# Hybrid recurrent and gated-linear-attention layer with top-8 mixture of experts

A Trainium2 kernel in raw Bass, and a series of changes to it. Each change is traced through the code, then its result is given.

The kernel runs one layer over 512 tokens: a mixing phase with a gated linear recurrence and chunked gated linear attention, then a router, a shared expert and 128 routed experts. In the mixing phase PE works through a fixed list of jobs on eight PSUM banks; `job_done` announces each product, and `act_emptied` or `dve_emptied` tells PE that a bank is free. The expert phase places its buffers on bytes that the mixing phase released and loops over up to 159 blocks of 128 rows, three per trip, skipping blocks whose `live_of` is 0. For each block DVE finds the row numbers, Pool gathers the rows, PE, ACT and DVE compute the expert with weights that SP loads into three slots, and Pool scatter-adds the result into `sum_dram`. In this phase the engines are ordered by explicit semaphores whose counts are functions of the block number.

## The inputs

The reference program's inputs, by name, type and shape:

~~~text
x: float32 [1, 512, 1024]
c: float32 [1, 1024]
ada_w: float32 [1, 1024, 6144]
ada_b: float32 [1, 6144]
norm1_g: float32 [1, 1024]
w_in: float32 [1, 1024, 7184]
conv_w: float32 [1, 4, 1024]
conv_b: float32 [1, 1024]
rg_wa: float32 [1, 8, 128, 128]
rg_ba: float32 [1, 1024]
rg_wx: float32 [1, 8, 128, 128]
rg_bx: float32 [1, 1024]
rg_lambda: float32 [1, 1024]
gla_w_up: float32 [1, 16, 512]
gla_b_up: float32 [1, 512]
gla_norm_g: float32 [1, 4, 256]
w_branch_a: float32 [1, 1024, 1024]
w_branch_b: float32 [1, 1024, 1024]
w_out: float32 [1, 1024, 1024]
norm2_g: float32 [1, 1024]
router_w: float32 [1, 1024, 128]
router_b: float32 [1, 128]
exp_w_gu: float32 [1, 128, 1024, 512]
exp_w_down: float32 [1, 128, 256, 1024]
shared_w_gu: float32 [1, 1024, 512]
shared_w_down: float32 [1, 256, 1024]
final_g: float32 [1024]
~~~

## The kernel

This version passes the check below. Parts that the changes do not touch are left out, as marked.

~~~python
from contextlib import ExitStack
import concourse.bass as bass
from concourse import mybir
ALU = mybir.AluOpType
ACT = mybir.ActivationFunctionType
F32 = mybir.dt.float32
BF16 = mybir.dt.bfloat16
U32 = mybir.dt.uint32
AX_X = mybir.AxisListType.X
P = 128
T = 512
TT = T // P
D = 1024
KT = D // P
NC = 512
CHUNK = 64
NCHUNK = T // CHUNK
HEADS = 4
DK = 128
DV = 256
RANK = 16
RNN_BLOCKS = 8
CONV_W = 4
RG_C = 8.0
EPS = 1e-6
E = 128
TOP_K = 8
DE = 256
MOE_BLOCKS = (T * TOP_K - E) // P + E
UNROLL = 3
assert MOE_BLOCKS % UNROLL == 0
TABLE = MOE_BLOCKS + UNROLL
ROUTED_SCALE = 2.5
BANKS = 8
W_RX, W_RG, W_Q, W_K, W_V, W_OG, W_LR, W_GA, W_GB = 0, 1024, 2048, 2560, 3072, 4096, 5120, 5136, 6160
def plan():
# ... lines 37 to 39 left out
    jobs += [("lr", "act")]
    jobs += [(("gate", t), "dve") for t in range(TT)]
    jobs += [(("v", n, t), "act") for n in range(2) for t in range(TT)]
    jobs += [(("rem", t), "act") for t in range(TT)]
# ... lines 44 to 54 left out
    for n in range(2):
        jobs += [(("rx", j), "dve") for j in range(4 * n, 4 * n + 4)]
        jobs += [((g, j), "act") for j in range(4 * n, 4 * n + 4) for g in ("ra", "ri")]
        jobs += [(("ada", c), "dve") for c in range(4 + 4 * n, 8 + 4 * n)]
    for gate, y in (("gb", "yb"), ("ga", "ya")):
        for n in range(2):
            jobs += [((gate, j), "act") for j in range(4 * n, 4 * n + 4)]
            jobs += [((y, j), "dve") for j in range(4 * n, 4 * n + 4)]
    jobs += [(("out", n, t), "dve") for n in range(2) for t in range(TT)]
    jobs += [(("u2T", t, g), "act") for t in range(TT) for g in range(2)]
    jobs += [(("router", t), "act") for t in range(TT)]
    jobs += [(("sgu", t), "dve") for t in range(TT)]
    jobs += [("count", "dve"), ("pos", "dve"), ("bstart_col", "dve"), ("bstart_row", "dve"), ("table", "dve")]
    jobs += [(("shT", t), "act") for t in range(TT)]
    jobs += [(("sdown", n, t), "act") for n in range(2) for t in range(TT)]
    return jobs
def layer_program(nc, x, c, ada_w, ada_b, norm1_g, w_in, conv_w, conv_b, rg_wa, rg_ba, rg_wx, rg_bx,
# ... lines 72 to 74 left out
    J = {name: n for n, (name, _) in enumerate(jobs)}
    emptied_by = [engine for _, engine in jobs]
    emptied_n = [emptied_by[:n + 1].count(emptied_by[n]) for n in range(len(jobs))]
    with ExitStack() as ctx:
        def sb(name, shape, dt=F32, where=ctx):
            return where.enter_context(nc.sbuf_tensor(name, shape, dt))
        def sem(name):
            return ctx.enter_context(nc.semaphore(name))
        psum = ctx.enter_context(nc.psum_tensor("psum", [P, BANKS, NC], F32))
        u2_dram = nc.dram_tensor("u2_rows", (T, D), F32, kind="Internal").ap()
        sum_dram = nc.dram_tensor("expert_sum", (T + P, D), F32, kind="Internal").ap()
        x_tok = sb("x_tok", [P, TT, D])
        ident = sb("ident", [P, P])
        ones = sb("ones", [P, P])
        tri = sb("tri", [P, P], BF16)
        ones_b = sb("ones_b", [P, P], BF16)
        iota_row = sb("iota_row", [P, P])
        block_start = sb("block_start", [P, TABLE])
        eps = sb("eps", [P, 1])
        step_word = sb("step_word", [1, 1])
        dummy_row = sb("dummy_row", [P, 1])
        stat = sb("stat", [P, 8])
        rstd = sb("rstd", [P, 8])
        mods = sb("mods", [P, 8, NC])
        g2_row = mods[:, 6:8, :].rearrange("p a b -> p (a b)")
        ring = sb("ring", [P, 2, KT, NC])
        row_a = sb("row_a", [P, D])
        tmp_tok = sb("tmp_tok", [P, 2, D])
        mix = ExitStack()
        uT = sb("uT", [P, KT, T], F32, mix)
        oT = sb("oT", [P, KT, T], F32, mix)
        hgT = sb("hgT", [P, KT, T], F32, mix)
        v_tok = sb("v_tok", [P, TT, D], F32, mix)
        mT = v_tok[:, :, :].rearrange("p t (a n) -> p (t a) n", a=2)
        er = sb("er", [P, TT, NC], F32, mix)
# ... lines 110 to 129 left out
        CW, CB, BA, BX, LAM, GN = 0, 32, 40, 48, 56, 64
        mix.close()
        moe = ExitStack()
        w_gu = sb("w_gu", [P, UNROLL, KT, 2 * DE], F32, moe)
        w_dn = sb("w_dn", [P, UNROLL, 2, D], F32, moe)
        u2T = sb("u2T", [P, KT, T], F32, moe)
        xg = sb("xg", [P, UNROLL, D], F32, moe)
        xT = sb("xT", [P, KT, P], F32, moe)
        y_rows = sb("y_rows", [P, D], F32, moe)
# ... lines 139 to 151 left out
        expert_of = sb("expert_of", [1, TABLE], U32, moe)
        live_of = sb("live_of", [1, TABLE], U32, moe)
        pick = scores[:, 0:2].bitcast(BF16).rearrange("p a (b n) -> p (a b) n", b=2)
        pick_cols = sb("pick_cols", [P, TT, 5], BF16, moe)
        tok_cols = sb("tok_cols", [P, TT, 2], F32, moe)
        got = sb("got", [P, 8], F32, moe)
        row_idx = sb("row_idx", [P, UNROLL, 1], U32, moe)
        row_w = sb("row_w", [P, UNROLL], F32, moe)
        gate_h = sel[:, 0:2].rearrange("p a n -> p (a n)")
        h_tok = sel[:, 2:4].rearrange("p a n -> p (a n)")
# ... lines 162 to 169 left out
        dve_own = sem("dve_own")
        pool_own = sem("pool_own")
        consts_ready = sem("consts_ready")
        x_in = sem("x_in")
# ... lines 174 to 178 left out
        c_rep_ready = sem("c_rep_ready")
        sums1, sums2, sums3 = [sem(f"sums{i}") for i in (1, 2, 3)]
        roots1, roots2, roots3 = [sem(f"roots{i}") for i in (1, 2, 3)]
        u_ready = sem("u_ready")
# ... lines 183 to 197 left out
        m_ready = sem("m_ready")
        h_res = sem("h_res")
        n2_in = sem("n2_in")
        u2_ready = sem("u2_ready")
# ... lines 202 to 207 left out
        over_ready = sem("over_ready")
        tables_ready = sem("tables_ready")
        sgate_ready = sem("sgate_ready")
        sh_ready = sem("sh_ready")
        xg_zero = sem("xg_zero")
        w_loaded = [sem(f"w_loaded{s}") for s in range(UNROLL)]
        pick_ready = sem("pick_ready")
        idx_psum = sem("idx_psum")
        idx_ready = sem("idx_ready")
        gathered = [sem(f"gathered{s}") for s in range(UNROLL)]
        xT_psum = sem("xT_psum")
        xT_ready = sem("xT_ready")
        gu_done = sem("gu_done")
        silu_done = sem("silu_done")
        h_ready = sem("h_ready")
        hT_psum = sem("hT_psum")
        hT_ready = sem("hT_ready")
        y_psum = sem("y_psum")
        y_ready = sem("y_ready")
        scattered = sem("scattered")
        experts_done = sem("experts_done")
        found = sem("found")
        step_done = sem("step_done")
        sum_started = sem("sum_started")
        h2_res = sem("h2_res")
        sum_in = sem("sum_in")
        out_ready = sem("out_ready")
        stored = sem("stored")
        def bank(name):
            return psum[:, J[name] % BANKS, :]
        def wait_job(eng, name):
            eng.wait_ge(job_done, J[name] + 1)
        def wait_emptied(eng, name):
            n = J[name]
            eng.wait_ge(act_emptied if emptied_by[n] == "act" else dve_emptied, emptied_n[n])
        class Own:
            def __init__(self, eng, s):
                self.eng, self.s, self.n = eng, s, 0
            def __call__(self, ins):
                self.n += 1
                ins.then_inc(self.s, 1)
            def settle(self):
                self.eng.wait_ge(self.s, self.n)
# ... lines 251 to 258 left out
        for n in range(2):
            chunks += [(("rx", n), k_major(wl)[:, :, W_RX + n * NC:W_RX + (n + 1) * NC], ("rx", 4 * n + 3))]
            chunks += [(("ada", i), k_major(ada_w[0])[:, :, i * NC:(i + 1) * NC], ("ada", i)) for i in range(4 + 4 * n, 8 + 4 * n)]
        for gate, y, col, w in (("gb", "yb", W_GB, w_branch_b), ("ga", "ya", W_GA, w_branch_a)):
            for n in range(2):
                chunks += [((gate, n), k_major(wl)[:, :, col + n * NC:col + (n + 1) * NC], (gate, 4 * n + 3)),
                           ((y, n), k_major(w[0])[:, :, n * NC:(n + 1) * NC], (y, 4 * n + 3))]
        chunks += [(("out", n), k_major(w_out[0])[:, :, n * NC:(n + 1) * NC], ("out", n, TT - 1)) for n in range(2)]
        chunks += [("sgu", k_major(shared_w_gu[0]), ("sgu", TT - 1))]
        chunks += [("sdown", shared_w_down[0].rearrange("(j p) n -> p j n", p=P), ("sdown", 1, TT - 1))]
        C = {name: n for n, (name, _, _) in enumerate(chunks)}
        def chunk(name):
            return ring[:, C[name] % 2]
        def wait_chunk(eng, name):
            eng.wait_ge(chunk_in[C[name] % 2], 16 * (C[name] // 2 + 1))
# ... lines 274 to 278 left out
        x_rows = x[0].rearrange("(t p) d -> p t d", p=P)
        SMALL = 7
        GU, HT, IDX, Y0 = 2, 3, 4, 5
        moe_bank = lambda n: psum[:, n, :]
        block = ctx.enter_context(nc.Block())
        @block.sync
        def _(sp):
            for n, (name, src, _) in enumerate(chunks):
                if n >= 2:
                    wait_job(sp, chunks[n - 2][2])
                dst = sdown_w if name == "sdown" else ring[:, n % 2]
                sp.dma_start(dst, src).then_inc(chunk_in[n % 2], 16)
            wait_job(sp, ("out", 1, TT - 1))
            wait_emptied(sp, ("out", 1, TT - 1))
            sp.wait_ge(tables_ready, 1)
            def load_expert(b, s, done=None):
                live = sp.value_load(live_of[0:1, bass.ds(b, 1)], min_val=0, max_val=1)
                with sp.If(live > 0):
                    e = sp.value_load(expert_of[0:1, bass.ds(b, 1)], min_val=0, max_val=E - 1)
                    if done is not None:
                        sp.wait_ge(y_psum, done)
                    sp.dma_start(w_gu[:, s], expert_gu[bass.ds(e, 1)].rearrange("o p k f -> p (o k) f")).then_inc(w_loaded[s], 16)
                    sp.dma_start(w_dn[:, s], expert_dn[bass.ds(e, 1)].rearrange("o p j n -> p (o j) n")).then_inc(w_loaded[s], 16)
            for b in range(UNROLL):
                load_expert(b, b)
            with sp.Fori(0, MOE_BLOCKS // UNROLL) as i:
                for s in range(UNROLL):
                    b = i * UNROLL + s
                    load_expert(b + UNROLL, s, 2 * b + 2)
            sp.wait_ge(experts_done, 1)
            sp.dma_start(sum_tok, sum_dram[0:T].rearrange("(t p) d -> p t d", p=P)).then_inc(sum_in, 16)
            for t in range(TT):
                sp.wait_ge(out_ready, t + 1)
                sp.dma_start(out[0].rearrange("(t p) d -> p t d", p=P)[:, t], x_tok[:, t]).then_inc(stored, 16)
            sp.wait_ge(stored, 16 * TT)
        @block.gpsimd
        def _(pool):
            count = Own(pool, pool_own)
            def own(ins):
                count(ins)
                count.settle()
            own(pool.memset(ident[:], 0.0))
            own(pool.memset(ones[:], 1.0))
            own(pool.memset(ones_b[:], 1.0))
            own(pool.memset(later[:], 1.0))
            own(pool.memset(tri[:], 1.0))
            own(pool.memset(in_chunk[:], 0.0))
            own(pool.memset(eps[:], EPS))
            own(pool.memset(lrT, 1.0))
            own(pool.affine_select(ident[:], ident[:], [[-1, P]], ALU.not_equal, 1.0, base=0, channel_multiplier=1))
            own(pool.affine_select(later[:], later[:], [[-1, P]], ALU.is_gt, 0.0, base=0, channel_multiplier=1))
            own(pool.affine_select(tri[:], tri[:], [[1, P]], ALU.is_gt, 0.0, base=0, channel_multiplier=-1))
            own(pool.memset(in_chunk[0:CHUNK, 0:1], 1.0))
            own(pool.memset(in_chunk[CHUNK:P, 1:2], 1.0))
            own(pool.iota(iota_row[:], [[1, P]], base=0, channel_multiplier=0, allow_small_or_imprecise_dtypes=True))
            own(pool.iota(block_start[:], [[P, TABLE]], base=0, channel_multiplier=0, allow_small_or_imprecise_dtypes=True))
            own(pool.iota(dummy_row[:], [[0, 1]], base=T + 1, channel_multiplier=1, allow_small_or_imprecise_dtypes=True))
            own(pool.memset(later[CHUNK:P, 0:CHUNK], 0.0))
            pool.nop().then_inc(consts_ready, 1)
            pool.wait_ge(c_ready, 1)
            for k in range(KT):
                own(pool.tensor_scalar(c_rep[:, k], ones[:], c_col[:, k:k + 1], None, ALU.mult))
            pool.nop().then_inc(c_rep_ready, 1)
            wait_job(pool, ("out", 1, TT - 1))
            pool.memset(xg[:], 0.0).then_inc(xg_zero, 1)
            own(pool.iota(tok_cols[:, :, 0:1], [[0, TT], [0, 1]], base=1, channel_multiplier=1, allow_small_or_imprecise_dtypes=True))
            own(pool.iota(tok_cols[:, :, 1:2], [[P, TT], [0, 1]], base=0, channel_multiplier=0, allow_small_or_imprecise_dtypes=True))
            pool.nop().then_inc(xg_zero, 1)
            for t in range(2):
                pool.wait_ge(u2_out[t % 2], 32)
            pool.wait_ge(sum_started, 32)
            pool.wait_ge(tables_ready, 1)
            def step(n):
                if not isinstance(n, int) or n > 0:
                    pool.wait_ge(step_done, n)
                pool.tensor_tensor(step_word[:], ones[0:1, 0:1], ones[0:1, 0:1], ALU.mult).then_inc(step_done, 1)
            def gather(b, s, n):
                pool.wait_ge(idx_ready, b + 1)
                step(n)
                pool.indirect_dma_start(xg[:, s], None, u2_dram, bass.IndirectOffsetOnAxis(row_idx[:, s], 0),
                                        bounds_check=T - 1, oob_is_err=False).then_inc(gathered[s], 16)
            gather(0, 0, 0)
            gather(1, 1, 1)
            with pool.Fori(0, MOE_BLOCKS // UNROLL) as i:
                for s in range(UNROLL):
                    b = i * UNROLL + s
                    live = pool.value_load(live_of[0:1, bass.ds(b, 1)], min_val=0, max_val=1)
                    with pool.If(live > 0):
                        pool.wait_ge(xT_psum, 2 * b + 2)
                        gather(b + 2, (s + 2) % UNROLL, 3 * b + 2)
                        pool.wait_ge(y_ready, 2 * b + 2)
                        step(3 * b + 3)
                        pool.indirect_dma_start(sum_dram, bass.IndirectOffsetOnAxis(row_idx[:, s], 0), y_rows[:], None,
                                                compute_op=ALU.add, bounds_check=T + P - 1, oob_is_err=True).then_inc(scattered, 16)
                        pool.wait_ge(scattered, 16 * b + 16)
                        step(3 * b + 4)
            pool.nop().then_inc(experts_done, 1)
        @block.scalar
        def _(act):
            own = Own(act, act_own)
            act.dma_start(x_tok[:], x_rows).then_inc(x_in, 16)
            act.dma_start(c_col[:], c.rearrange("o (k p) -> p (o k)", p=P), allow_slow_non_contiguous=True).then_inc(small_in, 16)
            act.dma_start(vec_rows[CW:CW + 32, :], conv_w[0].rearrange("j (k p) -> (j k) p", p=P)).then_inc(rows_in, 16)
            for at, v in ((CB, conv_b), (BA, rg_ba), (BX, rg_bx), (LAM, rg_lambda)):
                act.dma_start(vec_rows[at:at + 8, :], v.rearrange("o (k p) -> (o k) p", p=P)).then_inc(rows_in, 16)
            act.dma_start(vec_rows[GN:GN + 8, :], gla_norm_g[0].rearrange("h (k p) -> (h k) p", p=P)).then_inc(rows_in, 16)
            act.dma_start(row_a[:], norm1_g.broadcast_to([P, D])).then_inc(small_in, 16)
            act.dma_start(sh1sc1[:].rearrange("p a n -> p (a n)"), ada_b[:, 0:4 * NC].broadcast_to([P, 4 * NC])).then_inc(small_in, 16)
            act.dma_start(mods[:].rearrange("p a n -> p (a n)"), ada_b[:, 4 * NC:12 * NC].broadcast_to([P, 8 * NC])).then_inc(small_in, 16)
            act.dma_start(wlr[:], k_major(wl)[:, :, W_LR:W_LR + RANK]).then_inc(small_in, 16)
            act.dma_start(wup[0:RANK, :], gla_w_up[0]).then_inc(small_in, 16)
            act.dma_start(wup[RANK:RANK + 1, :], gla_b_up).then_inc(small_in, 16)
            act.dma_start(gate_w[:, 0], rg_wa[0].rearrange("j p n -> p j n")).then_inc(gates_in, 16)
            act.dma_start(gate_w[:, 1], rg_wx[0].rearrange("j p n -> p j n")).then_inc(gates_in, 16)
            act.wait_ge(small_in, 16 * SMALL)
            act.activation(c_col[:], c_col[:], ACT.Silu).then_inc(c_ready, 1)
            act.wait_ge(x_in, 16)
            for t in range(TT):
                if t:
                    act.wait_ge(sums1, t)
                act.activation(tmp_tok[:, 0], x_tok[:, t], ACT.Square, accum_out=stat[:, t:t + 1]).then_inc(sums1, 1)
            act.wait_ge(sums1, TT)
            act.wait_ge(consts_ready, 1)
            act.activation(rstd[:, 0:TT], stat[:, 0:TT], ACT.Sqrt, bias=eps[:], scale=1.0 / D).then_inc(roots1, 1)
            for t in range(TT):
                for g in range(2):
                    wait_job(act, ("uT", t, g))
                    act.activation(uT[:, 4 * g:4 * g + 4, t * P:(t + 1) * P], bank(("uT", t, g)).rearrange("p (k n) -> p k n", k=4), ACT.Copy).then_inc(act_emptied, 1)
            wait_job(act, "lr")
            act.activation(lrT[0:RANK, :], bank("lr")[0:RANK, :], ACT.Copy).then_inc(act_emptied, 1)
            for t in range(TT):
                wait_emptied(act, ("gate", t))
                own(act.activation(er[:, t], la[:, t], ACT.Abs))
                own.settle()
                own(act.activation(er[:, t], er[:, t], ACT.Exp, scale=-1.0))
                own.settle()
                act.activation(er[:, t], er[:, t], ACT.Ln, bias=1.0).then_inc(log_ready, 1)
            wait_emptied(act, "vectors")
            own(act.activation(sp4[:, 0:8], vec[:, LAM:LAM + 8], ACT.Abs))
            own.settle()
            own(act.activation(sp4[:, 0:8], sp4[:, 0:8], ACT.Exp, scale=-1.0))
            own.settle()
            act.activation(sp4[:, 0:8], sp4[:, 0:8], ACT.Ln, bias=1.0).then_inc(sp_ready, 1)
            for n in range(2):
                for t in range(TT):
                    wait_job(act, ("v", n, t))
                    act.activation(v_tok[:, t, n * NC:(n + 1) * NC], bank(("v", n, t)), ACT.Copy).then_inc(act_emptied, 1)
# ... lines 426 to 458 left out
            for n in range(2):
# ... lines 460 to 471 left out
                for q in range(4):
                    j = 4 * n + q
                    act.wait_ge(ri_ready, j + 1)
                    wait_emptied(act, ("ra", j))
                    act.activation(tmpT[:, q], tau[:, q], ACT.Sqrt).then_inc(sqrt_ready, 1)
            for gate, y in (("gb", "yb"), ("ga", "ya")):
                for j in range(KT):
                    wait_job(act, (gate, j))
                    if gate == "gb" and j < 4:
                        act.wait_ge(rg_done, KT)
                    elif j >= 4:
                        wait_emptied(act, (y, j - 4))
                    else:
                        wait_emptied(act, ("yb", j + 4))
                    act.activation(tmpT[:, j % 4], bank((gate, j)), ACT.Sigmoid).then_inc(act_emptied, 1)
            act.dma_start(row_a[:], norm2_g.broadcast_to([P, D])).then_inc(n2_in, 16)
            act.wait_ge(h_res, TT)
            act.dma_start(router[:], k_major(router_w[0])).then_inc(router_in, 16)
            act.dma_start(bias_row[:], router_b.broadcast_to([P, E])).then_inc(router_in, 16)
            for t in range(TT):
                act.wait_ge(h_res, TT + t + 1)
                act.activation(xT[:].rearrange("p k n -> p (k n)"), x_tok[:, t], ACT.Square, accum_out=stat[:, 4 + t:5 + t]).then_inc(sums2, 1)
                act.wait_ge(sums2, t + 1)
                act.activation(rstd[:, 4 + t:5 + t], stat[:, 4 + t:5 + t], ACT.Sqrt, bias=eps[:], scale=1.0 / D).then_inc(roots2, 1)
            for t in range(TT):
                act.wait_ge(u2_ready, t + 1)
                act.dma_start(u2_dram.rearrange("(t p) d -> p t d", p=P)[:, t], tmp_tok[:, t % 2]).then_inc(u2_out[t % 2], 16)
                for g in range(2):
                    wait_job(act, ("u2T", t, g))
                    act.activation(u2T[:, 4 * g:4 * g + 4, t * P:(t + 1) * P], bank(("u2T", t, g)).rearrange("p (k n) -> p k n", k=4), ACT.Copy).then_inc(act_emptied, 1)
            for t in range(TT):
                wait_job(act, ("router", t))
# ... lines 504 to 521 left out
            def turned_rows(n):
                for g in range(2):
                    act.wait_ge(xT_psum, 2 * n + 1 + g)
                    act.activation(xT[:, 4 * g:4 * g + 4], moe_bank(g).rearrange("p (k n) -> p k n", k=4), ACT.Copy).then_inc(xT_ready, 1)
            turned_rows(0)
            act.wait_ge(tables_ready, 1)
            with act.Fori(0, MOE_BLOCKS // UNROLL) as i:
                for s in range(UNROLL):
                    b = i * UNROLL + s
                    live = act.value_load(live_of[0:1, bass.ds(b, 1)], min_val=0, max_val=1)
                    with act.If(live > 0):
                        act.wait_ge(gu_done, b + 1)
                        act.wait_ge(h_ready, b)
# ... lines 535 to 538 left out
                        for g in range(2):
                            act.wait_ge(y_psum, 2 * b + 1 + g)
                            act.activation(y_rows[:, g * NC:(g + 1) * NC], moe_bank(Y0 + g), ACT.Copy, scale=row_w[:, s:s + 1]).then_inc(y_ready, 1)
            for t in range(TT):
# ... lines 543 to 547 left out
        def _(dve):
            own = Own(dve, dve_own)
            tt, ts, stt = dve.tensor_tensor, dve.tensor_scalar, dve.scalar_tensor_tensor
            wait_job(dve, "vectors")
# ... lines 552 to 568 left out
            for t in range(TT):
                wait_job(dve, ("gate", t))
                dve.tensor_copy(la[:, t], bank(("gate", t))).then_inc(dve_emptied, 1)
            for t in range(TT):
                dve.wait_ge(log_ready, t + 1)
# ... lines 574 to 576 left out
            own.settle()
            ts(sp4[:, 8:16], sp4[:, 0:8], -RG_C / 2, None, ALU.mult).then_inc(sp_ready, 1)
            for t in range(TT):
                wait_job(dve, ("k", t))
# ... lines 581 to 583 left out
            for n in range(NCHUNK):
# ... lines 585 to 588 left out
                for g in range(2):
                    wait_job(dve, ("kv", n, g))
                    for h in range(2 * g, 2 * g + 2):
                        kv = bank(("kv", n, g))[:, (h % 2) * DV:(h % 2 + 1) * DV]
                        if n == 0:
                            ins = dve.tensor_copy(state[:, 0, h], kv)
                        else:
                            ins = stt(state[:, n % 2, h], state[:, (n - 1) % 2, h], decay[:, h, n:n + 1], kv, ALU.mult, ALU.add)
                        if h % 2 == 0:
                            own(ins)
                    ins.then_inc(dve_emptied, 1)
            for j in range(KT):
                h = j // 2
# ... lines 602 to 610 left out
            for n in range(2):
                for q in range(4):
# ... lines 613 to 617 left out
                    for d in range(1, CONV_W):
                        own.settle()
                        ins = stt(xr[:, q, d:T], rx[:, 0:T - d], tap(d), xr[:, q, d:T], ALU.mult, ALU.add)
                        if d < CONV_W - 1:
                            own(ins)
                    ins.then_inc(dve_emptied, 1)
                for q in range(4):
                    j = 4 * n + q
# ... lines 626 to 628 left out
                for q in range(4):
                    j = 4 * n + q
                    dve.wait_ge(sqrt_ready, j + 1)
                    own(ts(t1, tau[:, q], 1.0, None, ALU.add))
                    own.settle()
                    own(dve.reciprocal(t1, t1))
# ... lines 635 to 660 left out
            for n in range(2):
                for t in range(TT):
                    wait_job(dve, ("out", n, t))
                    if n or t:
                        dve.wait_ge(h_res, TT * n + t)
                    tt(t1, bank(("out", n, t)), mods[:, n], ALU.mult).then_inc(dve_emptied, 1)
                    wait_emptied(dve, ("out", n, t))
                    tt(x_tok[:, t, n * NC:(n + 1) * NC], x_tok[:, t, n * NC:(n + 1) * NC], t1, ALU.add).then_inc(h_res, 1)
            dve.wait_ge(n2_in, 16)
            own(stt(row_a[:], mods[:, 4:6].rearrange("p a n -> p (a n)"), 1.0, row_a[:], ALU.add, ALU.mult))
# ... lines 671 to 707 left out
            for t in range(TT):
                wait_job(dve, ("sgu", t))
                dve.wait_ge(sgate_ready, t + 1)
                tt(sh_tok[:, t], sgate, bank(("sgu", t))[:, DE:2 * DE], ALU.mult).then_inc(dve_emptied, 1)
            wait_job(dve, "count")
            dve.tensor_copy(n_col[:, 0:1], bank("count")[:, 0:1]).then_inc(dve_emptied, 1)
            wait_emptied(dve, "count")
            own(ts(n_col[:, 4:8], block_start[:, 0:TT], n_col[:, 0:1], None, ALU.is_lt))
            own.settle()
            own(dve.tensor_reduce(n_col[:, 1:2], n_col[:, 4:8], AX_X, ALU.add))
            own.settle()
            ts(nb_rep[:], ones_b[:], n_col[:, 1:2], None, ALU.mult).then_inc(nb_ready, 1)
            wait_job(dve, "pos")
            dve.tensor_copy(slot[:].rearrange("p t e -> p (t e)"), bank("pos")).then_inc(dve_emptied, 1)
            wait_job(dve, "bstart_col")
            tt(n_col[:, 3:4], bank("bstart_col")[:, 0:1], n_col[:, 1:2], ALU.add).then_inc(dve_emptied, 1)
            wait_emptied(dve, "bstart_col")
            own(ts(n_col[:, 3:4], n_col[:, 3:4], float(P), None, ALU.mult))
            own.settle()
            wait_job(dve, "bstart_row")
            ts(sel[:, 0], bank("bstart_row")[:, 0:E], float(P), 1.0, ALU.mult, ALU.add).then_inc(dve_emptied, 1)
            wait_emptied(dve, "bstart_row")
            ts(over[:], block_start[:], n_col[:, 3:4], None, ALU.is_ge).then_inc(over_ready, 1)
            for t in range(TT):
                own(tt(slot[:, t], slot[:, t], sel[:, 0], ALU.add))
            own.settle()
            own(tt(slot[:], slot[:], mask[:], ALU.mult))
            own.settle()
            own(ts(slot[:], slot[:], -1.0, None, ALU.add))
            wait_job(dve, "table")
            own(ts(live_of[0:1, :], bank("table")[0:1, 0:TABLE], float(E), None, ALU.is_lt))
            ts(expert_of[0:1, :], bank("table")[0:1, 0:TABLE], float(E - 1), None, ALU.min).then_inc(dve_emptied, 1)
            wait_emptied(dve, "table")
            dve.wait_ge(xg_zero, 2)
            own(dve.tensor_copy(pick_cols[:, :, 0:2], tok_cols[:]))
            own.settle()
            dve.nop().then_inc(tables_ready, 1)
            def pick_rows(n):
                e = dve.value_load(expert_of[0:1, bass.ds(n, 1)], min_val=0, max_val=E - 1)
                dve.wait_ge(idx_psum, n)
                for t in range(TT):
                    own_loop = ts(pick[:, t], iota_row[:], block_start[:, bass.ds(n, 1)], slot[:, t, bass.ds(e, 1)], ALU.add, ALU.is_equal)
                    own_loop.then_inc(pick_ready, 1)
                dve.tensor_copy(pick_cols[:, :, 2:5], w3[:, :, bass.ds(e, 1), :].rearrange("p t o w -> p t (o w)")).then_inc(pick_ready, 1)
            def find_rows(n, s):
                dve.wait_ge(idx_psum, n + 1)
                dve.tensor_copy(got[:, 0:5], moe_bank(IDX)[:, 0:5]).then_inc(found, 1)
                dve.wait_ge(found, 4 * n + 1)
                stt(got[:, 5:6], got[:, 0:1], -1.0, got[:, 1:2], ALU.add, ALU.add).then_inc(found, 1)
                dve.wait_ge(found, 4 * n + 2)
                stt(got[:, 6:7], got[:, 5:6], 0.0, dummy_row[:], ALU.is_lt, ALU.mult).then_inc(found, 1)
                stt(row_w[:, s:s + 1], got[:, 2:3], got[:, 3:4], got[:, 4:5], ALU.add, ALU.add).then_inc(found, 1)
                dve.wait_ge(found, 4 * n + 4)
                tt(row_idx[:, s], got[:, 5:6], got[:, 6:7], ALU.add).then_inc(idx_ready, 1)
            for n in range(2):
                pick_rows(n)
                find_rows(n, n)
            with dve.Fori(0, MOE_BLOCKS // UNROLL) as i:
                for s in range(UNROLL):
                    b = i * UNROLL + s
                    live = dve.value_load(live_of[0:1, bass.ds(b, 1)], min_val=0, max_val=1)
                    with dve.If(live > 0):
                        dve.wait_ge(silu_done, b + 1)
                        dve.wait_ge(hT_psum, b)
                        tt(h_tok, gate_h, moe_bank(GU)[:, DE:2 * DE], ALU.mult).then_inc(h_ready, 1)
                        pick_rows(b + 2)
                        dve.wait_ge(hT_psum, b + 1)
                        dve.wait_ge(y_psum, 2 * b)
                        dve.tensor_copy(hT, moe_bank(HT)[:, 0:2 * P].rearrange("p (j n) -> p j n", j=2)).then_inc(hT_ready, 1)
                        dve.wait_ge(scattered, 16 * b)
                        find_rows(b + 2, (s + 2) % UNROLL)
            dve.wait_ge(sum_in, 16)
            for t in range(TT):
# ... lines 781 to 791 left out
        def _(pe):
            def start_job(name):
                n = J[name]
                if n >= BANKS:
                    wait_emptied(pe, jobs[n - BANKS][0])
            def end_job(ins):
                ins.then_inc(job_done, 1)
            def product(name, lhs, rhs, dst=None, tiles=KT):
                start_job(name)
                dst = bank(name) if dst is None else dst
                for k in range(tiles):
                    mm = pe.matmul(dst, lhs(k), rhs(k), start=(k == 0), stop=(k == tiles - 1))
                end_job(mm)
            def turn(name, src, tiles):
                start_job(name)
                for i, k in enumerate(tiles):
                    mm = pe.transpose(bank(name)[:, i * P:(i + 1) * P], src(k), ident[:])
                end_job(mm)
            def feature_major(name, j, weights, acts):
                product(name, lambda k: weights[:, k, (j % 4) * P:(j % 4 + 1) * P], lambda k: acts[:, k])
            def token_major(name, t, weights, acts, tiles=KT):
                product(name, lambda k: acts[:, k, t * P:(t + 1) * P], lambda k: weights[:, k], tiles=tiles)
# ... lines 814 to 818 left out
            def ada(i):
                wait_chunk(pe, ("ada", i))
                product(("ada", i), lambda k: c_rep[:, k], lambda k: chunk(("ada", i))[:, k])
# ... lines 822 to 892 left out
            for gate, y, acts in (("gb", "yb", oT), ("ga", "ya", hgT)):
# ... lines 894 to 897 left out
                for n in range(2):
                    wait_chunk(pe, (gate, n))
                    for j in range(4 * n, 4 * n + 4):
                        feature_major((gate, j), j, chunk((gate, n)), uT)
# ... lines 902 to 940 left out
            def find(n):
                pe.wait_ge(pick_ready, 5 * n + 5)
                pe.wait_ge(idx_ready, n)
                for t in range(TT):
                    mm = pe.matmul(moe_bank(IDX)[:, 0:5], pick[:, t], pick_cols[:, t], start=(t == 0), stop=(t == TT - 1))
                mm.then_inc(idx_psum, 1)
            def turn_rows(n, s, uses):
                pe.wait_ge(gathered[s], uses)
                for k in range(KT):
                    mm = pe.transpose(moe_bank(k // 4)[:, (k % 4) * P:(k % 4 + 1) * P], xg[:, s, bass.ds(k, P, KT)], ident[:])
                    if k % 4 == 3:
                        mm.then_inc(xT_psum, 1)
            pe.wait_ge(act_emptied, emptied_by.count("act"))
            pe.wait_ge(dve_emptied, emptied_by.count("dve"))
            pe.wait_ge(tables_ready, 1)
            find(0)
            find(1)
            turn_rows(0, 0, 16)
            with pe.Fori(0, MOE_BLOCKS // UNROLL) as i:
                for s in range(UNROLL):
                    b = i * UNROLL + s
                    live = pe.value_load(live_of[0:1, bass.ds(b, 1)], min_val=0, max_val=1)
                    with pe.If(live > 0):
# ... lines 964 to 976 left out
                        for g in range(2):
                            for j in range(2):
                                mm = pe.matmul(moe_bank(Y0 + g), hT[:, j], w_dn[:, s, j, g * NC:(g + 1) * NC], start=(j == 0), stop=(j == 1))
                            mm.then_inc(y_psum, 1)
_INS = ["x", "c", "ada_w", "ada_b", "norm1_g", "w_in", "conv_w", "conv_b", "rg_wa", "rg_ba", "rg_wx", "rg_bx",
        "rg_lambda", "gla_w_up", "gla_b_up", "gla_norm_g", "w_branch_a", "w_branch_b", "w_out", "norm2_g",
        "router_w", "router_b", "exp_w_gu", "exp_w_down", "shared_w_gu", "shared_w_down", "final_g"]
def kernel(**inputs):
# ... lines 985 to 990 left out
    for name in _INS:
        a = _np.ascontiguousarray(inputs[name])
        arrays[f"in_{name}"] = a
        args.append(nc.dram_tensor(f"in_{name}", a.shape, _mybir.dt.from_np(a.dtype), kind="ExternalInput").ap())
    result = nc.dram_tensor("result", (1, T, D), _mybir.dt.float32, kind="ExternalOutput").ap()
# ... lines 996 to 999 left out
~~~

## The check

Each version is built for the chip and then run in the instruction-level simulator with its race detector on. The run must end, and the outputs must be finite and agree with the reference within bounds. A version can fail by a data race (a PSUM bank conflict among them), a semaphore race, a deadlock, NaN or inf, wrong values, a read of memory that it has not written, or a refusal by the build. The simulator fills memory that was never written with NaN and refuses most reads of bytes that still belong to an earlier tile.

## Change 1, to the kernel above

~~~diff
--- before.py
+++ after.py
@@ -91,7 +91,6 @@
         iota_row = sb("iota_row", [P, P])
         block_start = sb("block_start", [P, TABLE])
         eps = sb("eps", [P, 1])
-        step_word = sb("step_word", [1, 1])
         dummy_row = sb("dummy_row", [P, 1])
         stat = sb("stat", [P, 8])
         rstd = sb("rstd", [P, 8])
@@ -227,7 +226,6 @@
         scattered = sem("scattered")
         experts_done = sem("experts_done")
         found = sem("found")
-        step_done = sem("step_done")
         sum_started = sem("sum_started")
         h2_res = sem("h2_res")
         sum_in = sem("sum_in")
@@ -348,30 +346,28 @@
                 pool.wait_ge(u2_out[t % 2], 32)
             pool.wait_ge(sum_started, 32)
             pool.wait_ge(tables_ready, 1)
-            def step(n):
-                if not isinstance(n, int) or n > 0:
-                    pool.wait_ge(step_done, n)
-                pool.tensor_tensor(step_word[:], ones[0:1, 0:1], ones[0:1, 0:1], ALU.mult).then_inc(step_done, 1)
-            def gather(b, s, n):
+            def settled_wait():
+                pool.wait_ge(tables_ready, 1)
+            def gather(b, s):
                 pool.wait_ge(idx_ready, b + 1)
-                step(n)
+                settled_wait()
                 pool.indirect_dma_start(xg[:, s], None, u2_dram, bass.IndirectOffsetOnAxis(row_idx[:, s], 0),
                                         bounds_check=T - 1, oob_is_err=False).then_inc(gathered[s], 16)
-            gather(0, 0, 0)
-            gather(1, 1, 1)
+            gather(0, 0)
+            gather(1, 1)
             with pool.Fori(0, MOE_BLOCKS // UNROLL) as i:
                 for s in range(UNROLL):
                     b = i * UNROLL + s
                     live = pool.value_load(live_of[0:1, bass.ds(b, 1)], min_val=0, max_val=1)
                     with pool.If(live > 0):
                         pool.wait_ge(xT_psum, 2 * b + 2)
-                        gather(b + 2, (s + 2) % UNROLL, 3 * b + 2)
+                        gather(b + 2, (s + 2) % UNROLL)
                         pool.wait_ge(y_ready, 2 * b + 2)
-                        step(3 * b + 3)
+                        settled_wait()
                         pool.indirect_dma_start(sum_dram, bass.IndirectOffsetOnAxis(row_idx[:, s], 0), y_rows[:], None,
                                                 compute_op=ALU.add, bounds_check=T + P - 1, oob_is_err=True).then_inc(scattered, 16)
                         pool.wait_ge(scattered, 16 * b + 16)
-                        step(3 * b + 4)
+                        settled_wait()
             pool.nop().then_inc(experts_done, 1)
         @block.scalar
         def _(act):
~~~

The Pool queue's `step`, a small `tensor_tensor` counted on `step_done`, becomes `settled_wait`, which waits on `tables_ready`, and `step_word` and `step_done` are removed. Two things are to be checked: whether `idx_ready` and `xT_psum` alone order each gather against the writers of `row_idx` and the readers of `xg`, and whether `y_ready` and `scattered` alone order the scatter-adds and `experts_done`.

DVE ends each block's search with `tt(row_idx[:, s], got[:, 5:6], got[:, 6:7], ALU.add).then_inc(idx_ready, 1)`, one count per block, and `gather(b, s)` waits for `b + 1`. DVE rewrites slot `(s + 2) % UNROLL` only after `dve.wait_ge(scattered, 16 * b)`, when scatter `b - 1`, the slot's last reader, has landed. `turn_rows` raises `xT_psum` twice per block, so `2 * b + 2` covers blocks 0 to `b`. The gather for `b + 2` reuses the `xg` slot of block `b - 1`, which is already turned. The memset of `xg` stands behind `xg_zero`, on which DVE waits before it raises `tables_ready`.

ACT raises `y_ready` once per half of `y_rows`, so `2 * b + 2` means that both halves of block `b` are written. Pool then waits for `scattered` at `16 * b + 16`. Only one scatter-add is in flight, so the full 16 means that its data has landed. The `nop` that raises `experts_done` comes after those waits. `step` wrote a word of its own and waited for earlier steps alone; these four semaphores carry the order.

Verdict: it passes the check.

Result: the version passed the check.

## Change 2, on top of change 1

~~~diff
--- before.py
+++ after.py
@@ -91,6 +91,7 @@
         iota_row = sb("iota_row", [P, P])
         block_start = sb("block_start", [P, TABLE])
         eps = sb("eps", [P, 1])
+        step_word = sb("step_word", [1, 1])
         dummy_row = sb("dummy_row", [P, 1])
         stat = sb("stat", [P, 8])
         rstd = sb("rstd", [P, 8])
@@ -289,12 +290,10 @@
             wait_job(sp, ("out", 1, TT - 1))
             wait_emptied(sp, ("out", 1, TT - 1))
             sp.wait_ge(tables_ready, 1)
-            def load_expert(b, s, done=None):
+            def load_expert(b, s):
                 live = sp.value_load(live_of[0:1, bass.ds(b, 1)], min_val=0, max_val=1)
                 with sp.If(live > 0):
                     e = sp.value_load(expert_of[0:1, bass.ds(b, 1)], min_val=0, max_val=E - 1)
-                    if done is not None:
-                        sp.wait_ge(y_psum, done)
                     sp.dma_start(w_gu[:, s], expert_gu[bass.ds(e, 1)].rearrange("o p k f -> p (o k) f")).then_inc(w_loaded[s], 16)
                     sp.dma_start(w_dn[:, s], expert_dn[bass.ds(e, 1)].rearrange("o p j n -> p (o j) n")).then_inc(w_loaded[s], 16)
             for b in range(UNROLL):
@@ -302,7 +301,10 @@
             with sp.Fori(0, MOE_BLOCKS // UNROLL) as i:
                 for s in range(UNROLL):
                     b = i * UNROLL + s
-                    load_expert(b + UNROLL, s, 2 * b + 2)
+                    live = sp.value_load(live_of[0:1, bass.ds(b, 1)], min_val=0, max_val=1)
+                    with sp.If(live > 0):
+                        sp.wait_ge(y_psum, 2 * b + 2)
+                    load_expert(b + UNROLL, s)
             sp.wait_ge(experts_done, 1)
             sp.dma_start(sum_tok, sum_dram[0:T].rearrange("(t p) d -> p t d", p=P)).then_inc(sum_in, 16)
             for t in range(TT):
@@ -346,11 +348,8 @@
                 pool.wait_ge(u2_out[t % 2], 32)
             pool.wait_ge(sum_started, 32)
             pool.wait_ge(tables_ready, 1)
-            def settled_wait():
-                pool.wait_ge(tables_ready, 1)
             def gather(b, s):
                 pool.wait_ge(idx_ready, b + 1)
-                settled_wait()
                 pool.indirect_dma_start(xg[:, s], None, u2_dram, bass.IndirectOffsetOnAxis(row_idx[:, s], 0),
                                         bounds_check=T - 1, oob_is_err=False).then_inc(gathered[s], 16)
             gather(0, 0)
@@ -363,11 +362,9 @@
                         pool.wait_ge(xT_psum, 2 * b + 2)
                         gather(b + 2, (s + 2) % UNROLL)
                         pool.wait_ge(y_ready, 2 * b + 2)
-                        settled_wait()
                         pool.indirect_dma_start(sum_dram, bass.IndirectOffsetOnAxis(row_idx[:, s], 0), y_rows[:], None,
                                                 compute_op=ALU.add, bounds_check=T + P - 1, oob_is_err=True).then_inc(scattered, 16)
                         pool.wait_ge(scattered, 16 * b + 16)
-                        settled_wait()
             pool.nop().then_inc(experts_done, 1)
         @block.scalar
         def _(act):
~~~

The wait on `y_psum` moves out of `load_expert` into a block guarded by `live_of` at `b`, the `settled_wait` calls go, and an unused `step_word` is allocated. Two things are to be checked: whether every reload of `w_gu[:, s]` and `w_dn[:, s]` follows the last matmul of block `b`, and whether each indirect DMA is ordered by the waits that remain around it.

The last matmul of each half `g` carries `mm.then_inc(y_psum, 1)`, two counts per live block, so `2 * b + 2` follows the last read of `w_dn[:, s]` by block `b`. Those matmuls read `hT`, which derives from the gate and up products, so `w_gu[:, s]` is finished with too. `block_start` rises by 128 per block, so an entry of `over` that is 1 stays 1 and the live blocks are a prefix. A live `b + 3` therefore implies a live `b`, and the reload has the wait in front of it. PE runs block `b` under the same flag, so the awaited count is always raised.

Each gather still has `idx_ready` at `b + 1` directly before it and, in the loop, `xT_psum` at `2 * b + 2`. Each scatter-add has `y_ready` at `2 * b + 2` before it and `scattered` at `16 * b + 16` after it. Pool had already passed `tables_ready` before its first gather, so the deleted calls held nothing back. `step_word` only reserves a word.

Verdict: it passes the check.

Result: the version passed the check.

## Change 3, on top of change 2

~~~diff
--- before.py
+++ after.py
@@ -91,7 +91,6 @@
         iota_row = sb("iota_row", [P, P])
         block_start = sb("block_start", [P, TABLE])
         eps = sb("eps", [P, 1])
-        step_word = sb("step_word", [1, 1])
         dummy_row = sb("dummy_row", [P, 1])
         stat = sb("stat", [P, 8])
         rstd = sb("rstd", [P, 8])
@@ -313,10 +312,7 @@
             sp.wait_ge(stored, 16 * TT)
         @block.gpsimd
         def _(pool):
-            count = Own(pool, pool_own)
-            def own(ins):
-                count(ins)
-                count.settle()
+            own = Own(pool, pool_own)
             own(pool.memset(ident[:], 0.0))
             own(pool.memset(ones[:], 1.0))
             own(pool.memset(ones_b[:], 1.0))
~~~

The Pool queue's `own` becomes a plain `Own`, which counts each instruction on `pool_own` without waiting for it, and the unused `step_word` is removed. Two things are to be checked: whether the memsets of `ident`, `later`, `tri` and `in_chunk` are complete before later Pool instructions touch the same bytes, and whether `consts_ready`, `c_rep_ready` and `xg_zero` rise only after the writes they announce.

Pool starts with eight memsets, `ident` first and `lrT` last, and then issues `own(pool.affine_select(ident[:], ident[:], [[-1, P]], ALU.not_equal, 1.0, base=0, channel_multiplier=1))`, which reads and rewrites `ident`. `Own.__call__` counts in `self.n` and attaches `ins.then_inc(self.s, 1)`; the wait is in `settle`, and no line of the gpsimd block now calls it. The GPSIMD page of the Trainium skill states that a Pool instruction's completion gates whatever waits on its semaphore and does not hold back the next Pool instruction. Nothing waits on `pool_own`, so no semaphore orders the select's read of `ident` after the memset's write, which the check's race detector refuses. `later`, `tri` and `in_chunk` have the same gap.

`consts_ready`, `c_rep_ready` and the second count of `xg_zero` are raised by `nop`s. A `nop` runs on the sequencer once earlier instructions are dispatched, not completed, so the counts can rise over writes still in flight. That is a second fault, met later: the first `nop` stands behind the whole group of constants. The queue breaks at the first `affine_select`, a data race on `ident`.

Verdict: it fails with a data race.

Result: the version failed with a data race.

~~~text
RaceCondition: Single-core race (core 0)
READ(ident) without proper synchronization with prior op WRITE(ident) which is Pool instruction #5, but this READ is only synchronized with Pool instructions through #4.
Prior Instruction I-429 :  PL Memset out=[dt.float32@ident_set:[[128, 128], [1, 128]]] mode=Const constant=0  update:S[pool_own]++1
Current Instruction I-437 :  PL TensorScalarAffineSelect out=[dt.float32@ident_set:[[128, 128], [1, 128]]] in=[R[Pool_val_1065353216_438], dt.float32@ident_set:[[128, 128], [1, 128]]] base=0 pattern=[[-1, 128]] channel_multiplier=1 compare_op=AluOpType.not_equal fill_value=nan  update:S[pool_own]++1
~~~

## Change 4, to the kernel above

~~~diff
--- before.py
+++ after.py
@@ -295,8 +295,6 @@
                 live = sp.value_load(live_of[0:1, bass.ds(b, 1)], min_val=0, max_val=1)
                 with sp.If(live > 0):
                     e = sp.value_load(expert_of[0:1, bass.ds(b, 1)], min_val=0, max_val=E - 1)
-                    if done is not None:
-                        sp.wait_ge(y_psum, done)
                     sp.dma_start(w_gu[:, s], expert_gu[bass.ds(e, 1)].rearrange("o p k f -> p (o k) f")).then_inc(w_loaded[s], 16)
                     sp.dma_start(w_dn[:, s], expert_dn[bass.ds(e, 1)].rearrange("o p j n -> p (o j) n")).then_inc(w_loaded[s], 16)
             for b in range(UNROLL):
~~~

`load_expert` no longer waits on `y_psum` before its two weight loads, and its `done` argument is left unused. Two things are to be checked: whether the loads into `w_gu[:, s]` and `w_dn[:, s]` start only after the matmuls of the block that last used slot `s`, and whether each count of `w_loaded[s]` still stands for the block that the PE expects.

The prologue issues six DMAs, a `w_gu` and a `w_dn` load for each of blocks 0, 1 and 2. The first loop iteration has `b` = 0 and `s` = 0 and calls `load_expert(b + UNROLL, s, 2 * b + 2)`, which loads block 3 into slot 0. Block 3 is live: 512 tokens with 8 picks make 4096 rows, at least 32 blocks of 128. The value 2 arrives as `done` and is not read. From the prologue until `sp.wait_ge(experts_done, 1)` SP waits on no semaphore, so no matmul of block 0 need have started.

Each load adds 16 to `w_loaded[s]`, 32 per block. With the first load of `w_gu[:, 0]` still in flight, the second writes the same bytes on the same queue. The Trainium skill's DMA page says that sharing a queue does not order two writes; only the full completion count does, and SP waits on none. Both loads also feed one count, so it no longer names a block. This write over write is met first; overwriting weights under block 0's matmuls is the second fault.

Verdict: it fails with a data race.

Result: the version failed with a data race.

~~~text
RaceCondition: Single-core race (core 0)
WRITE(w_gu) without proper synchronization with prior op WRITE(w_gu) that updates w_loaded0 to 16, but this WRITE only waited on w_loaded0 >= 0. Both are SDMA packets (numbered per (queue, engine) ring, over the whole run, in the order their producers registered them): prior is packets on HWDGE queue of SP (qSPDynamicHW) engines 0,1,2,3,4,5,6,7,8,9,10,11,12,13,14,15 (#34 on engine 0); current is packets on HWDGE queue of SP (qSPDynamicHW) engines 0,1,2,3,4,5,6,7,8,9,10,11,12,13,14,15 (#40 on engine 0): same ring (engine 0), but no packet from #34 up to (not including) #40 carries DMB or WB, an [cut]
[cut]
~~~

## Change 5, to the kernel above

~~~diff
--- before.py
+++ after.py
@@ -304,7 +304,10 @@
             with sp.Fori(0, MOE_BLOCKS // UNROLL) as i:
                 for s in range(UNROLL):
                     b = i * UNROLL + s
-                    load_expert(b + UNROLL, s, 2 * b + 2)
+                    live = sp.value_load(live_of[0:1, bass.ds(b, 1)], min_val=0, max_val=1)
+                    with sp.If(live > 0):
+                        sp.wait_ge(y_psum, 2 * b + 2)
+                    load_expert(b + UNROLL, s)
             sp.wait_ge(experts_done, 1)
             sp.dma_start(sum_tok, sum_dram[0:T].rearrange("(t p) d -> p t d", p=P)).then_inc(sum_in, 16)
             for t in range(TT):
~~~

The loop's wait on `y_psum` moves from inside `load_expert`, under `live_of` at `b + UNROLL`, to before the call, under `live_of` at `b`. Two things are to be checked: whether the PE brings `y_psum` to `2 * b + 2` for every block on which the wait runs, and whether every load that overwrites `w_gu[:, s]` and `w_dn[:, s]` is preceded by that wait.

Under `with pe.If(live > 0):` PE raises `y_psum` twice per block, once per half `g`, and SP's wait for `2 * b + 2` runs under the same flag, `live_of` at `b`. `over` compares `block_start`, which rises by 128 per block, with a fixed end per expert, so its entries turn from 0 to 1 at most once and the live blocks are a prefix. For a live `b`, blocks 0 to `b` all run and give 2(`b` + 1) counts. The weights that block `b` needs were issued in the prologue or three blocks earlier, so SP's wait blocks nothing that PE is waiting for.

`load_expert(b + UNROLL, s)` leaves `done` as None and skips the inner wait. Its loads run only when block `b + 3` is live, which implies that `b` is live, so the wait has just run. The counted matmuls read `w_dn[:, s]` and an `hT` made from the products with `w_gu[:, s]`. Matmuls complete in program order, as the Trainium skill's TensorE page states, so both slots are free when they are overwritten.

Verdict: it passes the check.

Result: the version passed the check.

## Change 6, on top of change 2

~~~diff
--- before.py
+++ after.py
@@ -91,7 +91,6 @@
         iota_row = sb("iota_row", [P, P])
         block_start = sb("block_start", [P, TABLE])
         eps = sb("eps", [P, 1])
-        step_word = sb("step_word", [1, 1])
         dummy_row = sb("dummy_row", [P, 1])
         stat = sb("stat", [P, 8])
         rstd = sb("rstd", [P, 8])
@@ -387,8 +386,6 @@
             act.activation(c_col[:], c_col[:], ACT.Silu).then_inc(c_ready, 1)
             act.wait_ge(x_in, 16)
             for t in range(TT):
-                if t:
-                    act.wait_ge(sums1, t)
                 act.activation(tmp_tok[:, 0], x_tok[:, t], ACT.Square, accum_out=stat[:, t:t + 1]).then_inc(sums1, 1)
             act.wait_ge(sums1, TT)
             act.wait_ge(consts_ready, 1)
@@ -400,7 +397,7 @@
             wait_job(act, "lr")
             act.activation(lrT[0:RANK, :], bank("lr")[0:RANK, :], ACT.Copy).then_inc(act_emptied, 1)
             for t in range(TT):
-                wait_emptied(act, ("gate", t))
+                act.wait_ge(gate_ready, t + 1)
                 own(act.activation(er[:, t], la[:, t], ACT.Abs))
                 own.settle()
                 own(act.activation(er[:, t], er[:, t], ACT.Exp, scale=-1.0))
~~~

The `sums1` waits between the first `Square` activations go, the wait before `Abs` on `la[:, t]` moves from the job's emptied count to `gate_ready`, and `step_word` is removed. Two things are to be checked: whether the successive writes of `tmp_tok[:, 0]` are ordered with no wait between them, and whether `gate_ready` reaches `t + 1` after `la[:, t]` is written and before anything needs `log_ready`.

All four `Square` activations write their elementwise output to the same `tmp_tok[:, 0]`, 1024 words per partition, and their sums to separate columns `stat[:, t:t + 1]`. Each raises `sums1` by 1 on completion. ACT's first wait on that count is now `act.wait_ge(sums1, TT)`, after the loop. When the activation for `t` = 1 is issued, ACT has waited only on `x_in` and earlier inputs, so nothing shows that the activation for `t` = 0 has finished writing. ACT's queue keeps issue order, but back-to-back activations overlap, so issue order does not separate the two writes. The `Sqrt` does not read `tmp_tok`: it reads `stat[:, 0:TT]` and `eps`, after all four counts. The check's race detector still refuses two unordered writes of one buffer.

The copy into `la[:, t]` raises `dve_emptied`, while the `Abs` now waits on `gate_ready`. That wait stands after the `Square` loop, the `uT` copies and the `lr` copy on the ACT queue, so the `Square` loop is met first. The version fails with a write-write race on `tmp_tok`.

Verdict: it fails with a data race.

Result: the version failed with a data race.

~~~text
RaceCondition: Single-core race (core 0)
WRITE(tmp_tok) without proper synchronization with prior op WRITE(tmp_tok) which is Activation instruction #18, but this WRITE is only synchronized with Activation instructions through #0.
Prior Instruction I-649 : ACT Activation wait:S[x_in]>=16 out=[dt.float32@tmp_tok_set:[[2048, 128], [1, 1024]], dt.float32@stat_set:[[8, 128], [1, 1]]] in=[dt.float32@x_tok_set:[[4096, 128], [1, 1024]], 0, 1, 0] func=ActivationFunctionType.Square  update:S[sums1]++1
Current Instruction I-650 : ACT Activation out=[dt.float32@tmp_tok_set:[[2048, 128], [1, 1024]], dt.float32@stat_set+1:[[8, 128], [1, 1]]] in=[dt.float32@x_tok_set+1024:[[4096, 128], [1, 1024]], 0, 1, 0] func=ActivationFunctionType.Square  update:S[sums1]++1
~~~
